# Expert-gather start-up: filler matmuls around the routing step, gathers split into high and low token parts, and one low-token split moved after the first pick

A Trainium2 kernel in raw Bass, reviewed for correctness before it was run.

## The reference

~~~python
import math
import jax, jax.numpy as jnp
from jax import lax
import numpy as np
D_MODEL = 1024
BATCH = 1
SEQ = 256
DEPTH = 1
MLA_HEADS = 8
MLA_Q_RANK = 384
MLA_KV_RANK = 256
MLA_NOPE = 64
MLA_ROPE = 32
MLA_V = 64
MLA_SCALE = 1.0 / math.sqrt(MLA_NOPE + MLA_ROPE)
ROPE_THETA = 10000.0
FOX_HEADS = 8
FOX_DIM = 64
FOX_SCALE = 1.0 / math.sqrt(FOX_DIM)
D_FF = 2816
CONV_WIDTH = 3
BLOCK_Q = 128
EPS = 1e-6
N_ADA = 6
IN_SPLITS = (
    MLA_Q_RANK,
    MLA_KV_RANK,
    MLA_ROPE,
    FOX_HEADS * FOX_DIM,
    FOX_HEADS * FOX_DIM,
    FOX_HEADS * FOX_DIM,
    FOX_HEADS,
    D_MODEL,
    D_MODEL,
)
D_IN = sum(IN_SPLITS)
IN_OFFSETS = tuple(int(v) for v in np.cumsum(IN_SPLITS)[:-1])
def rmsnorm(x, g):
    xf = x.astype(jnp.float32)
    y = xf * lax.rsqrt(jnp.mean(xf * xf, axis=-1, keepdims=True) + EPS)
    return (y * g.astype(jnp.float32)).astype(x.dtype)
def rope(x, positions):
    r = x.shape[-1]
    inv_freq = ROPE_THETA ** (-jnp.arange(0, r, 2, dtype=jnp.float32) / r)
    ang = positions.astype(jnp.float32)[..., None] * inv_freq
    cos = jnp.cos(ang)[:, :, None, :]
    sin = jnp.sin(ang)[:, :, None, :]
    xf = x.astype(jnp.float32)
    x1, x2 = xf[..., : r // 2], xf[..., r // 2:]
    out = jnp.concatenate([x1 * cos - x2 * sin, x2 * cos + x1 * sin], axis=-1)
    return out.astype(x.dtype)
def causal_block_attention(q, k, v, scale, log_cum=None):
    b, s, h, dk = q.shape
    nb = s // BLOCK_Q
    idx = jnp.arange(nb)
    qb = q.reshape(b, nb, BLOCK_Q, h, dk).transpose(1, 0, 2, 3, 4)
    key_pos = jnp.arange(s)
    if log_cum is not None:
        f_keys = log_cum.transpose(0, 2, 1)
        fb = log_cum.reshape(b, nb, BLOCK_Q, h).transpose(1, 0, 2, 3)
        xs = (idx, qb, fb)
    else:
        xs = (idx, qb)
    def one_block(args):
        i, qi = args[0], args[1]
        logits = jnp.einsum('bqhd,bkhd->bhqk', qi, k,
                            preferred_element_type=jnp.float32) * scale
        if log_cum is not None:
            fi = args[2].transpose(0, 2, 1)
            logits = logits + (fi[..., :, None] - f_keys[:, :, None, :])
        q_pos = i * BLOCK_Q + jnp.arange(BLOCK_Q)
        mask = key_pos[None, :] <= q_pos[:, None]
        logits = jnp.where(mask[None, None], logits, -jnp.inf)
        p = jax.nn.softmax(logits, axis=-1)
        return jnp.einsum('bhqk,bkhd->bqhd', p.astype(v.dtype), v)
    out = lax.map(one_block, xs)
    return out.transpose(1, 0, 2, 3, 4).reshape(b, s, h, v.shape[-1])
def hybrid_mixer(h, positions, w_in, q_norm_g, w_uq, kv_norm_g, w_ukv, b_forget,
                 w_o_mla, w_o_fox, w_out):
    b, s, _ = h.shape
    proj = h @ w_in
    cq, ckv, k_rope, fq, fk, fv, f_logit, g_mla, g_fox = jnp.split(proj, IN_OFFSETS, axis=-1)
    q = (rmsnorm(cq, q_norm_g) @ w_uq).reshape(b, s, MLA_HEADS, MLA_NOPE + MLA_ROPE)
    q_nope, q_rope = q[..., :MLA_NOPE], q[..., MLA_NOPE:]
    kv = (rmsnorm(ckv, kv_norm_g) @ w_ukv).reshape(b, s, MLA_HEADS, MLA_NOPE + MLA_V)
    k_nope, v_mla = kv[..., :MLA_NOPE], kv[..., MLA_NOPE:]
    q_rope = rope(q_rope, positions)
    k_rope = rope(k_rope[:, :, None, :], positions)
    q_mla = jnp.concatenate([q_nope, q_rope], axis=-1)
    k_mla = jnp.concatenate(
        [k_nope, jnp.broadcast_to(k_rope, (b, s, MLA_HEADS, MLA_ROPE))], axis=-1)
    o_mla = causal_block_attention(q_mla, k_mla, v_mla, MLA_SCALE).reshape(b, s, MLA_HEADS * MLA_V)
    log_f = jax.nn.log_sigmoid(f_logit.astype(jnp.float32) + b_forget.astype(jnp.float32))
    f_cum = jnp.cumsum(log_f, axis=1)
    o_fox = causal_block_attention(
        fq.reshape(b, s, FOX_HEADS, FOX_DIM), fk.reshape(b, s, FOX_HEADS, FOX_DIM),
        fv.reshape(b, s, FOX_HEADS, FOX_DIM), FOX_SCALE, f_cum).reshape(b, s, FOX_HEADS * FOX_DIM)
    y = jax.nn.sigmoid(g_mla) * (o_mla @ w_o_mla) + jax.nn.sigmoid(g_fox) * (o_fox @ w_o_fox)
    return y @ w_out
def conv_ffn(h, w_up, conv_w, conv_b, w_down):
    s = h.shape[1]
    u = h @ w_up
    up = jnp.pad(u, ((0, 0), (CONV_WIDTH - 1, 0), (0, 0)))
    u = conv_b + sum(conv_w[j] * up[:, j:j + s] for j in range(CONV_WIDTH))
    gate, val = u[..., :D_FF], u[..., D_FF:]
    return (jax.nn.silu(gate) * val) @ w_down
def modulate(hn, shift, scale):
    return hn * (1.0 + scale[:, None, :]) + shift[:, None, :]
def first_inputs(seed: int = 0) -> dict:
    key = jax.random.key(seed)
    ks = jax.random.split(key, 24)
    nrm = lambda k, shape, fan: jax.random.normal(k, shape, jnp.float32) * (fan ** -0.5)
    L = DEPTH
    x = jax.random.normal(ks[0], (BATCH, SEQ, D_MODEL), jnp.float32)
    c = jax.random.normal(ks[1], (BATCH, D_MODEL), jnp.float32)
    offsets = jax.random.randint(ks[2], (BATCH, 1), 0, 4096, dtype=jnp.int32)
    positions = offsets + jnp.arange(SEQ, dtype=jnp.int32)[None, :]
    return {
        "x": x,
        "c": c,
        "positions": positions,
        "w_ada": 0.5 * nrm(ks[3], (L, D_MODEL, N_ADA * D_MODEL), D_MODEL),
        "b_ada": 0.01 * jax.random.normal(ks[4], (L, N_ADA * D_MODEL), jnp.float32),
        "norm_mix_g": 1.0 + 0.1 * jax.random.normal(ks[5], (L, D_MODEL), jnp.float32),
        "w_in": nrm(ks[6], (L, D_MODEL, D_IN), D_MODEL),
        "q_norm_g": 1.0 + 0.1 * jax.random.normal(ks[7], (L, MLA_Q_RANK), jnp.float32),
        "w_uq": nrm(ks[8], (L, MLA_Q_RANK, MLA_HEADS * (MLA_NOPE + MLA_ROPE)), MLA_Q_RANK),
        "kv_norm_g": 1.0 + 0.1 * jax.random.normal(ks[9], (L, MLA_KV_RANK), jnp.float32),
        "w_ukv": nrm(ks[10], (L, MLA_KV_RANK, MLA_HEADS * (MLA_NOPE + MLA_V)), MLA_KV_RANK),
        "b_forget": jax.random.uniform(ks[11], (L, FOX_HEADS), jnp.float32, 1.0, 6.0),
        "w_o_mla": nrm(ks[12], (L, MLA_HEADS * MLA_V, D_MODEL), MLA_HEADS * MLA_V),
        "w_o_fox": nrm(ks[13], (L, FOX_HEADS * FOX_DIM, D_MODEL), FOX_HEADS * FOX_DIM),
        "w_out": nrm(ks[14], (L, D_MODEL, D_MODEL), D_MODEL),
        "norm_ffn_g": 1.0 + 0.1 * jax.random.normal(ks[15], (L, D_MODEL), jnp.float32),
        "w_up": nrm(ks[16], (L, D_MODEL, 2 * D_FF), D_MODEL),
        "conv_w": nrm(ks[17], (L, CONV_WIDTH, 2 * D_FF), CONV_WIDTH),
        "conv_b": 0.01 * jax.random.normal(ks[18], (L, 2 * D_FF), jnp.float32),
        "w_down": nrm(ks[19], (L, D_FF, D_MODEL), D_FF),
        "norm_final_g": 1.0 + 0.1 * jax.random.normal(ks[20], (D_MODEL,), jnp.float32),
    }
def first_block(x, c, positions, w_ada, b_ada, norm_mix_g, w_in, q_norm_g, w_uq, kv_norm_g,
              w_ukv, b_forget, w_o_mla, w_o_fox, w_out, norm_ffn_g, w_up, conv_w, conv_b,
              w_down, norm_final_g):
    c_act = jax.nn.silu(c)
    for l in range(DEPTH):
        ada = c_act @ w_ada[l] + b_ada[l]
        sh_m, sc_m, g_m, sh_f, sc_f, g_f = jnp.split(ada, N_ADA, axis=-1)
        h = modulate(rmsnorm(x, norm_mix_g[l]), sh_m, sc_m)
        mix = hybrid_mixer(h, positions, w_in[l], q_norm_g[l], w_uq[l], kv_norm_g[l], w_ukv[l],
                           b_forget[l], w_o_mla[l], w_o_fox[l], w_out[l])
        x = x + g_m[:, None, :] * mix
        h = modulate(rmsnorm(x, norm_ffn_g[l]), sh_f, sc_f)
        x = x + g_f[:, None, :] * conv_ffn(h, w_up[l], conv_w[l], conv_b[l], w_down[l])
    return rmsnorm(x, norm_final_g)
D_MIX = D_MODEL
D_CONV = D_MIX // 2
D_ATTN = D_MIX - D_CONV
CONV_GROUPS = 8
HEAD_DIM = 64
V_DIM = 2 * HEAD_DIM
N_HEADS = D_ATTN // V_DIM
Q_WIDTH = N_HEADS * 2 * HEAD_DIM
D_IN_2 = 3 * D_CONV + 2 * Q_WIDTH + N_HEADS * V_DIM
Q_BLOCK = 128
N_EXPERT_GROUPS = 4
EXPERTS_PER_GROUP = 8
TOP_K = 2
D_EXPERT = D_MODEL // 2
def rms_norm(x, g):
    xf = x.astype(jnp.float32)
    y = xf * lax.rsqrt(jnp.mean(xf * xf, axis=-1, keepdims=True) + EPS)
    return (y * g.astype(jnp.float32)).astype(x.dtype)
def lambda_init(layer_idx):
    return 0.8 - 0.6 * math.exp(-0.3 * layer_idx)
def causal_depthwise_conv(u, w):
    K = w.shape[0]
    S = u.shape[1]
    up = jnp.pad(u, ((0, 0), (K - 1, 0), (0, 0)))
    y = up[:, 0:S, :] * w[0]
    for k in range(1, K):
        y = y + up[:, k:k + S, :] * w[k]
    return y
def short_conv_group(xc, b_gate, c_gate, conv_w, conv_out_g):
    y = b_gate * causal_depthwise_conv(c_gate * xc, conv_w)
    Bsz, S, _ = y.shape
    yg = y.reshape(Bsz, S, CONV_GROUPS, D_CONV // CONV_GROUPS)
    yg = rms_norm(yg, jnp.ones((D_CONV // CONV_GROUPS,), y.dtype))
    return yg.reshape(Bsz, S, D_CONV) * conv_out_g.astype(y.dtype)
def diff_attention_group(q, k, v, q_norm_g, k_norm_g, lq1, lk1, lq2, lk2, subln_g, lam_init):
    Bsz, S, _ = q.shape
    q = rms_norm(q.reshape(Bsz, S, N_HEADS, 2, HEAD_DIM), q_norm_g) * (HEAD_DIM ** -0.5)
    k = rms_norm(k.reshape(Bsz, S, N_HEADS, 2, HEAD_DIM), k_norm_g)
    v = v.reshape(Bsz, S, N_HEADS, V_DIM)
    qT = q.transpose(0, 2, 3, 1, 4)
    kT = k.transpose(0, 2, 3, 1, 4)
    vT = v.transpose(0, 2, 1, 3)
    lam = (jnp.exp(jnp.sum(lq1.astype(jnp.float32) * lk1.astype(jnp.float32)))
           - jnp.exp(jnp.sum(lq2.astype(jnp.float32) * lk2.astype(jnp.float32)))
           + lam_init)
    key_pos = jnp.arange(S)
    n_blocks = S // Q_BLOCK
    def one_block(i):
        start = i * Q_BLOCK
        qb = lax.dynamic_slice_in_dim(qT, start, Q_BLOCK, axis=3)
        s = jnp.einsum('bhcqd,bhckd->bhcqk', qb, kT).astype(jnp.float32)
        q_pos = start + jnp.arange(Q_BLOCK)
        mask = key_pos[None, :] <= q_pos[:, None]
        s = jnp.where(mask, s, -jnp.inf)
        p = jax.nn.softmax(s, axis=-1)
        a = (p[:, :, 0] - lam * p[:, :, 1]).astype(vT.dtype)
        return jnp.einsum('bhqk,bhkv->bqhv', a, vT)
    out = lax.map(one_block, jnp.arange(n_blocks))
    out = out.transpose(1, 0, 2, 3, 4).reshape(Bsz, S, N_HEADS, V_DIM)
    out = rms_norm(out, subln_g) * (1.0 - lam_init)
    return out.reshape(Bsz, S, D_ATTN)
def hierarchical_moe(h, w_router_group, w_router_expert, w_gate, w_up, w_down):
    T = h.shape[0]
    G, E = N_EXPERT_GROUPS, EXPERTS_PER_GROUP
    p_group = jax.nn.softmax(jnp.einsum('td,dg->tg', h, w_router_group).astype(jnp.float32), axis=-1)
    g_idx = jnp.argmax(p_group, axis=-1)
    g_gate = jnp.max(p_group, axis=-1)
    logits_e = jnp.einsum('td,de->te', h, w_router_expert).astype(jnp.float32).reshape(T, G, E)
    logits_sel = jnp.take_along_axis(logits_e, g_idx[:, None, None], axis=1)[:, 0]
    top_vals, top_idx = lax.top_k(logits_sel, TOP_K)
    top_w = jax.nn.softmax(top_vals, axis=-1)
    exp_w = jnp.sum(jax.nn.one_hot(top_idx, E, dtype=jnp.float32) * top_w[..., None], axis=1)
    comb = (jax.nn.one_hot(g_idx, G, dtype=jnp.float32)[:, :, None]
            * exp_w[:, None, :] * g_gate[:, None, None]).astype(h.dtype)
    y = jnp.zeros_like(h)
    for g in range(G):
        hg = jnp.einsum('td,edf->tef', h, w_gate[g])
        hu = jnp.einsum('td,edf->tef', h, w_up[g])
        act = jax.nn.silu(hg) * hu * comb[:, g, :, None]
        y = y + jnp.einsum('tef,efd->td', act, w_down[g])
    return y
def second_inputs(seed: int = 0) -> dict:
    key = jax.random.key(seed)
    ks = jax.random.split(key, 20)
    f32 = jnp.float32
    G, E, F = N_EXPERT_GROUPS, EXPERTS_PER_GROUP, D_EXPERT
    def nrm(k, shape, scale):
        return jax.random.normal(k, shape, f32) * scale
    return {
        "x": nrm(ks[0], (BATCH, SEQ, D_MODEL), 1.0),
        "attn_norm_g": 1.0 + nrm(ks[1], (DEPTH, D_MODEL), 0.02),
        "w_in": nrm(ks[2], (DEPTH, D_MODEL, D_IN_2), D_MODEL ** -0.5),
        "conv_w": nrm(ks[3], (DEPTH, CONV_WIDTH, D_CONV), CONV_WIDTH ** -0.5),
        "conv_out_g": 1.0 + nrm(ks[4], (DEPTH, D_CONV), 0.02),
        "q_norm_g": 1.0 + nrm(ks[5], (DEPTH, HEAD_DIM), 0.02),
        "k_norm_g": 1.0 + nrm(ks[6], (DEPTH, HEAD_DIM), 0.02),
        "lambda_q1": nrm(ks[7], (DEPTH, HEAD_DIM), 0.1),
        "lambda_k1": nrm(ks[8], (DEPTH, HEAD_DIM), 0.1),
        "lambda_q2": nrm(ks[9], (DEPTH, HEAD_DIM), 0.1),
        "lambda_k2": nrm(ks[10], (DEPTH, HEAD_DIM), 0.1),
        "attn_subln_g": 1.0 + nrm(ks[11], (DEPTH, V_DIM), 0.02),
        "w_out": nrm(ks[12], (DEPTH, D_MIX, D_MODEL), D_MIX ** -0.5),
        "ffn_norm_g": 1.0 + nrm(ks[13], (DEPTH, D_MODEL), 0.02),
        "w_router_group": nrm(ks[14], (DEPTH, D_MODEL, G), D_MODEL ** -0.5),
        "w_router_expert": nrm(ks[15], (DEPTH, D_MODEL, G * E), D_MODEL ** -0.5),
        "w_exp_gate": nrm(ks[16], (DEPTH, G, E, D_MODEL, F), D_MODEL ** -0.5),
        "w_exp_up": nrm(ks[17], (DEPTH, G, E, D_MODEL, F), D_MODEL ** -0.5),
        "w_exp_down": nrm(ks[18], (DEPTH, G, E, F, D_MODEL), F ** -0.5),
    }
def second_block(x, attn_norm_g, w_in, conv_w, conv_out_g, q_norm_g, k_norm_g,
              lambda_q1, lambda_k1, lambda_q2, lambda_k2, attn_subln_g, w_out,
              ffn_norm_g, w_router_group, w_router_expert, w_exp_gate, w_exp_up, w_exp_down):
    Bsz, S, D = x.shape
    split_points = [D_CONV, 2 * D_CONV, 3 * D_CONV,
                    3 * D_CONV + Q_WIDTH, 3 * D_CONV + 2 * Q_WIDTH]
    h = x
    for l in range(DEPTH):
        lam_init = lambda_init(l)
        hn = rms_norm(h, attn_norm_g[l])
        proj = jnp.einsum('bsd,de->bse', hn, w_in[l])
        xc, b_gate, c_gate, q, k, v = jnp.split(proj, split_points, axis=-1)
        y_conv = short_conv_group(xc, b_gate, c_gate, conv_w[l], conv_out_g[l])
        y_attn = diff_attention_group(q, k, v, q_norm_g[l], k_norm_g[l],
                                      lambda_q1[l], lambda_k1[l], lambda_q2[l], lambda_k2[l],
                                      attn_subln_g[l], lam_init)
        mix = jnp.concatenate([y_conv, y_attn], axis=-1)
        h = h + jnp.einsum('bse,ed->bsd', mix, w_out[l])
        hn2 = rms_norm(h, ffn_norm_g[l]).reshape(Bsz * S, D)
        y_ffn = hierarchical_moe(hn2, w_router_group[l], w_router_expert[l],
                                 w_exp_gate[l], w_exp_up[l], w_exp_down[l])
        h = h + y_ffn.reshape(Bsz, S, D)
    return h
def setup_inputs(seed=0):
    out = dict(first_inputs(seed))
    for name, value in second_inputs(seed + 1).items():
        if name != "x":
            out[name + "_2"] = value
    return out
def reference(
    x, c, positions, w_ada, b_ada, norm_mix_g, w_in, q_norm_g, w_uq, kv_norm_g, w_ukv, b_forget,
    w_o_mla, w_o_fox, w_out, norm_ffn_g, w_up, conv_w, conv_b, w_down, norm_final_g,
    attn_norm_g_2, w_in_2, conv_w_2, conv_out_g_2, q_norm_g_2, k_norm_g_2, lambda_q1_2,
    lambda_k1_2, lambda_q2_2, lambda_k2_2, attn_subln_g_2, w_out_2, ffn_norm_g_2,
    w_router_group_2, w_router_expert_2, w_exp_gate_2, w_exp_up_2, w_exp_down_2,
):
    x = first_block(
        x, c, positions, w_ada, b_ada, norm_mix_g, w_in, q_norm_g, w_uq, kv_norm_g, w_ukv,
        b_forget, w_o_mla, w_o_fox, w_out, norm_ffn_g, w_up, conv_w, conv_b, w_down,
        norm_final_g,
    )
    return second_block(
        x, attn_norm_g_2, w_in_2, conv_w_2, conv_out_g_2, q_norm_g_2, k_norm_g_2, lambda_q1_2,
        lambda_k1_2, lambda_q2_2, lambda_k2_2, attn_subln_g_2, w_out_2, ffn_norm_g_2,
        w_router_group_2, w_router_expert_2, w_exp_gate_2, w_exp_up_2, w_exp_down_2,
    )
_drawn_inputs = setup_inputs
def setup_inputs(seed=0):
    import zlib
    import numpy as np
    out = dict(_drawn_inputs(seed))
    spreads = {}
    factors = {'q_norm_g': 3.365,
     'kv_norm_g': 2.671,
     'conv_b': 3.641,
     'q_norm_g_2': 2.728,
     'k_norm_g_2': 3.502,
     'lambda_k2_2': 3.998,
     'conv_out_g_2': 11.115,
     'attn_subln_g_2': 12.358,
     'ffn_norm_g_2': 5.17}
    for name, (base, spread) in spreads.items():
        noise = np.random.default_rng([zlib.crc32(name.encode()), seed]).standard_normal(out[name].shape)
        drawn = base * np.exp(spread * noise) if base else spread * noise
        out[name] = __import__('jax').numpy.asarray(drawn.astype(out[name].dtype))
    for name, factor in factors.items():
        out[name] = (out[name] * factor).astype(out[name].dtype)
    return out
~~~

## The kernel before

This version passed the check below.

Parts that the change does not touch are left out, as marked.

~~~python
import math
from contextlib import ExitStack
import numpy as np
import concourse.bass as bass
from concourse import mybir
F32 = mybir.dt.float32
F32R = mybir.dt.float32r
I32 = mybir.dt.int32
ALU = mybir.AluOpType
ACT = mybir.ActivationFunctionType
AX_X = mybir.AxisListType.X
P = 128
SEQ = 256
TT = SEQ // P
D = 1024
KD = D // P
EPS = 1e-6
NEG = -1e30
Q_RANK, KV_RANK, ROPE = 384, 256, 32
HEADS = 8
NOPE, VDIM, FOXD = 64, 64, 64
QK = NOPE + ROPE
HALF = ROPE // 2
ATT = HEADS * VDIM
MLA_SCALE = 1.0 / math.sqrt(QK)
FOX_SCALE = 1.0 / math.sqrt(FOXD)
D_FF = 2816
FT = D_FF // P
CONV_W = 3
D_CONV = 512
N_HEADS2, HEAD2, V2 = 4, 64, 128
LAM_INIT = 0.8 - 0.6 * math.exp(0.0)
GROUPS, EPG, D_EXP = 4, 8, 512
EXPERTS = GROUPS * EPG
CAP = 64
PER_IT = 4
UP_A = 6
TURNS = EXPERTS // PER_IT
LG = GROUPS + EXPERTS
PAIRS = EXPERTS // 2
UNIT = 8 * D_EXP
FIRST_BANKS = (3, 1, 6, 7)
UNITS = 10
PER_PAIR = 6
PER_PASS = PER_PAIR * PAIRS
Y_PASS = 4 * PAIRS + 2
E_PASS = 2 * PAIRS + 1
SLOT = 8 * 512
RING1 = 3
CHUNK = 2 * 512
CHUNKS = 4
EARLY, TAIL = 7, 8
ROW = {}
# ... lines 54 to 63 left out
N_COLS = _at
XT_BASE = {1: 0, 2: KD, 4: 3 * KD}
SQ_BASE = {0: 0, 1: KD, 2: 2 * KD}
IN_BASE = {0: 0, 1: KD, 3: 2 * KD}
SH_M, SC_M, G_M, SH_F, SC_F, G_F = (i * KD for i in range(6))
# ... lines 69 to 159 left out
def build(nc, t, out):
    ctx = ExitStack()
    sems = {}
    def S(name):
        if name not in sems:
            sems[name] = ctx.enter_context(nc.semaphore(name))
        return sems[name]
    def sb(name, shape, dt=F32):
        return ctx.enter_context(nc.sbuf_tensor(name, shape, dt))
    with ctx:
        ps = ctx.enter_context(nc.psum_tensor("ps", [P, 8, 512], F32))
# ... lines 171 to 174 left out
        with nc.sbuf_tensor("wl", [P, CHUNKS, CHUNK], F32R) as wl:
            pass
        slot6 = sb("slot6", [P, SLOT])
        with nc.sbuf_tensor("wh", [P, CHUNKS, CHUNK], F32R) as wh:
# ... lines 179 to 181 left out
        with nc.sbuf_tensor("hL", [P, KD, SEQ], F32R) as hL, nc.sbuf_tensor("hH", [P, KD, SEQ], F32R) as hH:
            pass
        slot7 = sb("slot7", [P, 2 * KD * SEQ])
        with nc.sbuf_tensor("under_y0", [P, 8 * SEQ], F32), nc.sbuf_tensor("y_tok0", [P, D], F32) as y_tok0:
            pass
        aH = sb("aH", [P, 12, SEQ], F32R)
        with nc.sbuf_tensor("under_y1", [P, 8 * SEQ], F32), nc.sbuf_tensor("y_tok1", [P, D], F32) as y_tok1:
# ... lines 189 to 191 left out
        with nc.sbuf_tensor("eH", [P, D], F32R) as eH, nc.sbuf_tensor("eL", [P, D], F32R) as eL, \
                nc.sbuf_tensor("pick1", [P, TT, 2 * P], F32R) as pick1, nc.sbuf_tensor("pick0", [P, TT, 2 * P], F32R) as pick0:
# ... lines 194 to 196 left out
        with nc.sbuf_tensor("under_pickT", [P, 1536], F32), nc.sbuf_tensor("pickT", [P, SEQ], F32R) as pickT:
# ... lines 198 to 243 left out
        CKQ = Q_RANK + KV_RANK + ROPE
# ... lines 245 to 323 left out
        W = {k: t[k] for k in t}
        items, n_chunk, base_loaded, _ = dense_items()
        IT = {it["name"]: it for it in items}
# ... lines 327 to 331 left out
        GATE_STEPS = [a for a in range(2 * HEADS) if a % 4 != 2]
# ... lines 333 to 337 left out
        UNIT_RING = {3: "bg", 5: "w2o_attn", 7: "w2o_conv"}
# ... lines 339 to 473 left out
        def _(act):
# ... lines 475 to 786 left out
            for i in range(4):
                hf, tt = divmod(i, 2)
                cs = slice(512 * hf, 512 * hf + 512)
                act.wait_ge(S("res_turned"), i + 1)
                nc.scalar.activation(hnH[:, tt, cs], ps[:, 4 + 2 * tt + hf, :], ACT.Copy).then_inc(S("hn_high"), 1)
                nc.scalar.activation(y_tok[tt][:, cs], ps[:, 4 + 2 * tt + hf, :], ACT.Copy).then_inc(S("y_sum"), 1)
            act.wait_ge(S("y_sum"), 4)
            for tt in range(TT):
                if tt:
                    act.wait_ge(S("row_sq"), 1)
                nc.scalar.activation(wc[:, 0:D], y_tok[tt][:], ACT.Square, accum_out=ssq[:, tt:tt + 1]).then_inc(S("row_sq"), 1)
            def gather_out(turn, i, bank):
                act.wait_ge(S("gathered"), turn * 4 + (i + 1))
                for kk in range(2):
                    g2 = ROW["ffn_g2"] + 2 * i + kk
# ... lines 802 to 859 left out
        def _(pe):
            def mm(o_, l, r, start, stop):
                return nc.tensor.matmul(o_, l, r, start=start, stop=stop, skip_group_check=True)
            def chunk(name, ci, xh, xl, by_token, banks=None, first=True, last=True, ready=None, between=None):
                it = IT[name]
                n = it["n"]
# ... lines 866 to 869 left out
                for kk in range(kn):
# ... lines 871 to 878 left out
                    if by_token:
                        for tt in range(TT):
# ... lines 881 to 883 left out
                            mm(o_, xl[:, k, ts], h, False, False)
                            ins = mm(o_, xh[:, k, ts], l, False, sp_)
                    else:
                        for m in range(n // P):
                            cs = slice(m * P, m * P + P)
                            o_ = ps[:, b0 + m // 2, 256 * (m % 2):256 * (m % 2) + 256]
                            mm(o_, h[:, cs], xh[:, k, :], st and m % 2 == 0, False)
                            mm(o_, h[:, cs], xl[:, k, :], False, False)
                            ins = mm(o_, l[:, cs], xh[:, k, :], False, sp_)
                ins.then_inc(S("chunk_used"), 1)
            def linear(name, xh, xl, by_token, banks=None, first=True, last=True, ready=None):
                for ci in range(len(IT[name]["chunks"])):
                    chunk(name, ci, xh, xl, by_token, banks, first, last, ready)
            def ada_part(third, i):
                it = IT[f"ada{third}{i}"]
# ... lines 899 to 917 left out
            def turn_cols(i, c0, n):
                pe.wait_ge(S("ada_row"), i)
                for c in range(c0, c0 + n, P):
                    ins = nc.tensor.transpose(ps[:, 6, c:c + P], ada_row[:, c:c + P], ident[:])
                ins.then_inc(S("ada_turned"), 1)
            def ada_turn(n):
                pe.wait_ge(S("ada_row"), n)
                for s in range(4):
                    ins = nc.tensor.transpose(ps[:, 6, s * P:s * P + P], ada_row[:, s * P:s * P + P], ident[:])
                ins.then_inc(S("ada_turned"), 1)
            def norm_totals(n, bank, k0=0, k1=KD):
                rows_n = 2 if n == 2 else 1
                for k in range(k0, k1):
                    pe.wait_ge(S("norm_sq"), SQ_BASE[n] + k + 1)
                    for tt in range(TT):
                        ins = mm(ps[:, bank, rows_n * tt:rows_n * tt + rows_n], n_sq[:, k, tt * P:tt * P + P],
                                 gain_sq[:, k, :] if n == 2 else ones[:, 0:1], k == 0 and tt == 0, k == KD - 1)
                if k1 == KD:
                    ins.then_inc(S("norm_sum"), 1)
            def norm_spread(ready, count, src, bank, c0=0):
                pe.wait_ge(S(ready), count)
                for tt in range(TT):
                    ins = mm(ps[:, bank, c0 + tt * P:c0 + tt * P + P], src[:, tt:tt + 1].to_broadcast([P, P]), ident[:],
                             c0 == 0 and tt == 0, True)
                ins.then_inc(S("norm_bc"), 1)
            pe.wait_ge(S("consts"), 1)
            pe.wait_ge(S("c_steps"), 1)
            for k in range(KD):
                ins = mm(ps[:, 2 + k // 4, P * (k % 4):P * (k % 4) + P], cact[:, k:k + 1].to_broadcast([P, P]), ident[:],
                         k % 4 == 0, True)
            ins.then_inc(S("c_steps"), 1)
# ... lines 949 to 953 left out
            def keep_warm(n):
                for _ in range(n):
                    mm(ps[:, IT["cq"]["acc"], 0:P], ones, ident[:], True, True)
            turn_cols(1, 0, 256)
            ada_cols("shift0", 256)
# ... lines 959 to 977 left out
            for j in range(5):
                for tt in range(TT):
                    src = cqkv[:, tt, j * P:j * P + P]
                    ins = nc.tensor.transpose(ps[:, 4 + j // 2, 256 * (j % 2) + P * tt:256 * (j % 2) + P * tt + P], src, ident[:])
                if j % 2 or j == 4:
                    ins.then_inc(S("lat_turned"), 1)
# ... lines 984 to 988 left out
            mm(ps[:, 6, 256:264], tri, logf[:, 0, :], False, True)
            mm(ps[:, 6, 264:272], ones, logf[:, 0, :], False, False)
            mm(ps[:, 6, 264:272], tri, logf[:, 1, :], False, True).then_inc(S("f_cum"), 1)
            for r in (0, 64):
# ... lines 993 to 1007 left out
            for i in range(4):
                for src, bank, sem, free in ((q_tok, 4, "q_turned", "qT_out"), (k_tok, 6, "k_turned", "kT_out")):
                    if i >= 2:
                        pe.wait_ge(S(free), i - 1)
                    for hh in range(2):
                        for tt in range(TT):
                            c0 = 256 * hh + P * tt
                            ins = nc.tensor.transpose(ps[0:QK, bank + i % 2, c0:c0 + P], src[:, tt, 2 * i + hh, :], ident[:])
                    ins.then_inc(S(sem), 1)
            def fox_scores(a):
                if a >= 2:
                    pe.wait_ge(S("att_in"), a)
                for tt, (c0, n) in enumerate(((0, P), (P, 2 * P))):
# ... lines 1021 to 1023 left out
                    for i in range(2):
                        r = slice(64 * i, 64 * i + HEADS)
                        ins = mm(ps[:, 2 + i, c0:c0 + n], ident[r, 64 * i + a + i:64 * i + a + i + 1].to_broadcast([HEADS, P]),
                                 nFT[r, 0:n], False, True)
                        if tt == 1:
# ... lines 1029 to 1038 left out
            def turn(a):
# ... lines 1040 to 1042 left out
                for i, c0 in enumerate((0, P, 2 * P)):
                    ins = nc.tensor.transpose(ps[:, 4, i * P:i * P + P], prob_of(a)[:, c0:c0 + P], ident[:])
                ins.then_inc(S("att_turned"), 1)
            def values(a):
# ... lines 1047 to 1057 left out
            def gate_chunk(i):
                if i and i % 4 == 0:
                    pe.wait_ge(S("gate_out"), 2 * (i // 4) + 2)
                chunk(f"g{1 + i // 4}", i % 4, hH, hL, False)
# ... lines 1062 to 1096 left out
            for m in range(4):
                o_ = ps[:, it["acc"] + m // 2, 256 * (m % 2):256 * (m % 2) + 256]
                for kk in range(2):
                    h = wh[:, c % CHUNKS, kk * it["n"] + m * P:kk * it["n"] + m * P + P]
                    l = wl[:, c % CHUNKS, kk * it["n"] + m * P:kk * it["n"] + m * P + P]
                    mm(o_, h, hH[:, 6 + kk, :], False, False)
                    mm(o_, h, hL[:, 6 + kk, :], False, False)
                    ins = mm(o_, l, hH[:, 6 + kk, :], False, kk == 1)
                if m == 1:
                    ins.then_inc(S("wo_bank"), 1)
# ... lines 1107 to 1127 left out
            for m in range(KD):
                o_ = ps[:, 4 + m // 2, 256 * (m % 2):256 * (m % 2) + 256]
                for kk in range(2):
                    h = wh[:, (it["c0"] + kk) % CHUNKS, m * P:m * P + P]
                    l = wl[:, (it["c0"] + kk) % CHUNKS, m * P:m * P + P]
                    mm(o_, h, aH[:, 8 + kk, :], False, False)
                    mm(o_, h, aL[:, 8 + kk, :], False, False)
                    ins = mm(o_, l, aH[:, 8 + kk, :], False, kk == 1)
                    if m == KD - 1:
                        ins.then_inc(S("chunk_used"), 1)
                if m % 2 and m < KD - 1:
                    ins.then_inc(S("down_bank"), 1)
            in_2 = ("norm_in", [IN_BASE[3] + k + 1 for k in range(KD)])
# ... lines 1141 to 1154 left out
            chunk("xc", 0, hH, hL, False)
            def turn_in(src, bank, sem):
                for i in range(2):
                    for hh in range(2):
                        for tt in range(TT):
                            h = 2 * i + hh
                            ins = nc.tensor.transpose(ps[:, bank + i, 256 * hh + P * tt:256 * hh + P * tt + P],
                                                      src[:, tt, h * P:h * P + P], ident[:])
                    ins.then_inc(S(sem), 1)
            chunk("xc", 1, hH, hL, False)
            pe.wait_ge(S("v2_out"), 2)
            pe.wait_ge(S("lam_steps"), 1)
            mm(ps[:, 0, 0:2], ones, lam[:, 0:2], True, True).then_inc(S("lam_steps"), 1)
            pe.wait_ge(S("qn"), 1)
            pe.wait_ge(S("r12_out"), 1)
# ... lines 1170 to 1184 left out
            def turn2(h):
# ... lines 1186 to 1188 left out
                for i, c0 in enumerate((0, P, 2 * P)):
                    ins = nc.tensor.transpose(ps[:, 4, i * P:i * P + P], prob_of(N1 + 2 * h)[:, c0:c0 + P], ident[:])
                ins.then_inc(S("diff_turned"), 1)
            def turn_o2(h):
# ... lines 1193 to 1195 left out
                for tt in range(TT):
                    ins = nc.tensor.transpose(ps[:, 5 - h % 2, P * tt:P * tt + P], o2[:, tt, h * P:h * P + P], ident[:])
                ins.then_inc(S("o2_turned"), 1)
            def values2(h):
# ... lines 1200 to 1239 left out
            for m in (4, 5, 6, 7, 0, 1, 2, 3):
                if m == 0:
                    pe.wait_ge(S("cy_ready"), 2)
                cs = slice(m * P, m * P + P)
                o_ = ps[:, m // 2, 256 * (m % 2):256 * (m % 2) + 256]
                mm(o_, wh[:, c % CHUNKS, cs], aH[:, 4, :], m % 2 == 0, False)
                mm(o_, wh[:, c % CHUNKS, cs], aL[:, 4, :], False, False)
                ins = mm(o_, wl[:, c % CHUNKS, cs], aH[:, 4, :], False, False)
            ins.then_inc(S("chunk_used"), 1)
            o_in = ("mix_low", [1, 2, 3, 4])
# ... lines 1250 to 1253 left out
            for tt in range(TT):
                for m in range(4):
                    c0 = 8 * tt + 2 * m
                    ins = mm(ps[:, 6, c0:c0 + 2], csq[:, m, tt * P:tt * P + P], half_ind[:], tt == 0 and m == 0, True)
            ins.then_inc(S("cv_sum"), 1)
            turn_o2(3)
            chunk("w2o_attn", 2, aH[:, 4:8], aL[:, 4:8], False, 0, True, False, o_in)
            pe.wait_ge(S("cv_rstd"), 1)
            for m in range(4):
                for tt in range(TT):
                    for g in range(2):
                        c0 = 8 * tt + 2 * m + g
                        ins = mm(ps[64 * g:64 * g + 64, 6 + m // 2, 256 * (m % 2) + P * tt:256 * (m % 2) + P * tt + P],
                                 rstd[:, c0:c0 + 1].to_broadcast([P, 64]), ident[:], tt == 0 and m % 2 == 0, True)
            ins.then_inc(S("cv_bc"), 1)
            chunk("w2o_attn", 3, aH[:, 4:8], aL[:, 4:8], False, 0, True, False, o_in)
            for ci in range(3):
                chunk("w2o_conv", ci, aH, aL, False, 0, False, True, ("mix_low", [5, 6, 7, 8]))
            def router(k):
                pe.wait_ge(S("xT_ready"), XT_BASE[4] + max(k + 1, 2))
                for tt in range(TT):
                    ins = mm(lg[:, tt, :], xT[:, k, tt * P:tt * P + P], wr[:, k, :], k == 0 and tt == 0, k == KD - 1)
                return ins
            def turn_res(i):
                hf, tt = divmod(i, 2)
                for j in range(4):
                    ins = nc.tensor.transpose(ps[:, 4 + 2 * tt + hf, j * P:j * P + P],
                                              xT[:, 4 * hf + j, tt * P:tt * P + P], ident[:])
                ins.then_inc(S("res_turned"), 1)
            pe.wait_ge(S("router_scaled"), 1)
            pe.wait_ge(S("mixF"), 4)
            it = IT["w2o_conv"]
            c = it["c0"] + 3
            pe.wait_ge(S("chunk_low"), c + 1)
            pe.wait_ge(S("mix_low"), 8)
            for m in range(KD):
                cs = slice(m * P, m * P + P)
                o_ = ps[:, m // 2, 256 * (m % 2):256 * (m % 2) + 256]
                mm(o_, wh[:, c % CHUNKS, cs], aH[:, 3, :], False, False)
                mm(o_, wh[:, c % CHUNKS, cs], aL[:, 3, :], False, False)
                ins = mm(o_, wl[:, c % CHUNKS, cs], aH[:, 3, :], False, True)
                if m % 2:
                    ins.then_inc(S("chunk_used" if m == KD - 1 else "w2o_bank"), 1)
                if m in (3, 5):
                    router(m - 3)
                    router(m - 2)
            for k in range(4, KD):
                ins = router(k)
            ins.then_inc(S("logits"), 1)
            for i in range(4):
                turn_res(i)
            pe.wait_ge(S("sel"), 1)
            s0, s1 = (sel[:, tt].rearrange("p g e -> p (g e)") for tt in range(TT))
            mm(ps[:, 2, 0:32], tri_r, s0, True, True)
            mm(ps[:, 2, 32:64], ones_r, s0, False, False)
            mm(ps[:, 2, 32:64], tri_r, s1, False, True)
            mm(ps[0:1, 2, 64:96], ones_r[:, 0:1], s0, False, False)
            mm(ps[0:1, 2, 64:96], ones_r[:, 0:1], s1, False, True).then_inc(S("places"), 1)
            def gather(parity, i, bank):
                pick = pick_in[parity]
                for kk in range(2):
                    k = 2 * i + kk
                    o_ = ps[:, bank, 256 * kk:256 * kk + 256]
                    for tt in range(TT):
                        mm(o_, hnH[:, tt, k * P:k * P + P], pick[:, tt, :], kk == 0 and tt == 0, False)
                        ins = mm(o_, hnL[:, tt, k * P:k * P + P], pick[:, tt, :], False, tt == TT - 1)
                ins.then_inc(S("gathered"), 1)
            def slots_of(parity, r, pair):
                pick = pick_in[parity].bitcast(F32)
                for tt in range(TT):
                    mm(ps[:, 5, 256:259], pick[:, tt, P * r:P * r + P], comb[:, tt, pair, :], tt == 0, tt == TT - 1)
                for tt in range(TT):
                    ins = nc.tensor.transpose(ps[:, 5, P * tt:P * tt + P], pick[:, tt, P * r:P * r + P], ident[:])
                ins.then_inc(S("pick_turned"), 1)
            def gate_or_up(p, part, q):
                for half in range(2):
                    u = PER_PAIR * q + 2 * part + half
                    pe.wait_ge(*unit_loaded(u, p))
                    w = unit(u)
                    for kk in range(4):
                        k = 4 * half + kk
                        if part == 0 and q % 2 == 0 and k % 2 == 0:
                            pe.wait_ge(S("xg_out"), p * (4 * TURNS) + (2 * q + k // 2 + 1))
                        for j in range(2):
                            c0 = 64 * (2 * (q % 2) + j)
                            ins = mm(ps[64 * j:64 * j + 64, part, :], xg[:, k, c0:c0 + 64],
                                     w[:, 2048 * j + 512 * kk:2048 * j + 512 * kk + 512], k == 0, k == KD - 1)
                    ins.then_inc(S("unit_used"), 1)
            def put(tt, c0, n, bank):
                mm(ps[:, bank, 0:n], pickT[:, P * tt:P * tt + P], eH[:, c0:c0 + n], True, False)
                mm(ps[:, bank, 0:n], pickT[:, P * tt:P * tt + P], eL[:, c0:c0 + n], False, True).then_inc(S("e_put"), 1)
            pe.wait_ge(S("npass_ready"), 1)
            n = pe.value_load(npass[0:1, 0:1], min_val=1, max_val=SEQ // CAP)
            with pe.Fori(0, n) as p:
                pe.wait_ge(S("pick_half"), p * (2 * TURNS) + 2)
                for i in range(4):
                    if i % 2 == 0:
                        pe.wait_ge(S("hn_low"), i + 2)
                    gather(0, i, FIRST_BANKS[i])
                for q in range(PAIRS):
                    pair = p * PAIRS + q
                    turn, parity = p * TURNS + (q // 2 + 1), (q // 2 + 1) % 2
                    y_sum = p * Y_PASS + 4 * q
                    filled = q % 2 and q < PAIRS - 1
                    gate_or_up(p, 0, q)
                    if q == 0:
                        pe.wait_ge(S("sel"), 2)
                        slots_of(0, 0, 0)
                    gate_or_up(p, 1, q)
                    def put_last(half):
                        for i in (range(0, 2), range(2, 4))[half]:
                            hf, tt = divmod(i, 2)
                            put(tt, 512 * hf, 512, (3, 4, 6, 7)[i])
                    if q:
                        pe.wait_ge(S("e_low"), p * E_PASS + 2 * q)
                        pe.wait_ge(S("pickT_out"), pair)
                        if q >= 2:
                            pe.wait_ge(S("y_sum"), y_sum)
                        put_last(0)
                        if filled:
                            put_last(1)
                    pe.wait_ge(S("e_act"), pair + 1)
                    for f in range(4):
                        ins = nc.tensor.transpose(ps[:, 2, f * P:f * P + P], eact[:, f * P:f * P + P], ident[:])
                    ins.then_inc(S("e_turned"), 1)
                    if q and not filled:
                        put_last(1)
                    if filled:
                        pe.wait_ge(S("pickT_out"), pair + 1)
                        pe.wait_ge(S("pick_half"), turn * 2 + 2)
                        slots_of(parity, 0, q + 1)
                        for i in range(2):
                            pe.wait_ge(S("y_sum"), y_sum + (i + 3))
                            gather(parity, i, 6 + i)
                    for hf in range(2):
                        u = PER_PAIR * q + 4 + hf
                        if hf == 0:
                            pe.wait_ge(S("e_actT"), pair + 1)
# ... lines 1392 to 1401 left out
                        ins.then_inc(S("unit_used"), 1)
                        if q % 2 == 0 and hf == 0:
                            pe.wait_ge(S("pickT_out"), pair + 1)
                            slots_of((q // 2) % 2, 1, q + 1)
                        if filled:
                            pe.wait_ge(S("xg_out"), turn * 4 + (hf + 1))
                            gather(parity, 2 + hf, 6 + hf)
                for quarter in range(2):
                    if quarter == 0:
# ... lines 1411 to 1431 left out
        def _(dve):
            chain = [0]
            V = nc.vector
# ... lines 1435 to 1448 left out
            def mean_sq(dst, src, width, sem):
                V.tensor_scalar(dst, src, 1.0 / width, EPS, ALU.mult, ALU.add).then_inc(S(sem), 1)
            def norm_mean(n, count, bank):
                rows_n = 2 if n == 2 else 1
                dve.wait_ge(S("norm_sum"), count)
                cols = ps[:, bank, 0:rows_n * TT].rearrange("p (t r) -> p r t", t=TT)
                mean_sq(ms[:, 0:TT], cols[:, 0, :], D, "norm_ms")
                return cols
            def norm_apply(n, bc, scale, shift, between=None):
                def low(k):
# ... lines 1459 to 1465 left out
                for k in range(KD):
                    V.scalar_tensor_tensor(out=n_t[:, k, :], in0=xT[:, k, :], scalar=scale[:, k:k + 1], in1=bc,
                                           op0=ALU.mult, op1=ALU.mult).then_inc(S("norm_t"), 1)
                    if k >= 2:
                        low(k - 2)
                    if k == 4 and between is not None:
                        between()
                low(KD - 2)
# ... lines 1474 to 1525 left out
            def cols_out(i, c0, n, name, at):
# ... lines 1527 to 1529 left out
                m = 4 * (n // P)
                return V.tensor_tensor(adaT[:, at:at + m].rearrange("p (q s) -> p q s", q=4),
                                       ps[:, 6, c0:c0 + n].rearrange("p (s q r) -> p q s r", s=n // P, q=4)[:, :, :, 0],
                                       colT[:, ROW["b_ada"] + at:ROW["b_ada"] + at + m].rearrange("p (q s) -> p q s", q=4),
# ... lines 1534 to 1692 left out
            for a in range(N1):
# ... lines 1694 to 1696 left out
                if a in GATE_STEPS:
                    split_gate(split, GATE_STEPS.index(a) + CHUNKS - 1)
                if a >= 3 and a % 2 == 1:
                    o_low((a - 3) // 2)
            split("of1", 1)
# ... lines 1702 to 1737 left out
            for i in range(2):
                if i == 0:
                    done("wo0")
                for j in range(4):
                    if i and j == 0:
                        dve.wait_ge(S("wo_bank"), 1)
                    elif i and j == 2:
                        done("wo1")
                    residual(4 * i + j, ps[:, IT[f"wo{i}"]["acc"] + j // 2, 256 * (j % 2):256 * (j % 2) + 256],
# ... lines 1747 to 1963 left out
                V.tensor_tensor(aL[:, m, :], cy[:, m, :], aH[:, m, :].bitcast(F32), ALU.subtract).then_inc(S("mix_low"), 1)
            split("w2o_conv", 2)
            V.tensor_copy(eL[:, 640:640 + 2 * P], tri_ones[:]).then_inc(S("mixF"), 1)
            for m in range(KD):
                if m == KD - 2:
                    done("w2o_conv")
                elif m % 2 == 0:
                    dve.wait_ge(S("w2o_bank"), m // 2 + 1)
                V.tensor_tensor(xT[:, m, :], ps[:, m // 2, 256 * (m % 2):256 * (m % 2) + 256], xT[:, m, :], ALU.add)\
                    .then_inc(S("xT_ready"), 1)
            def low_tokens(i):
                hf, tt = divmod(i, 2)
                cs = slice(512 * hf, 512 * hf + 512)
                dve.wait_ge(S("hn_high"), i + 1)
                dve.wait_ge(S("y_sum"), i + 1)
                V.tensor_tensor(hnL[:, tt, cs], y_tok[tt][:, cs], hnH[:, tt, cs].bitcast(F32), ALU.subtract)\
                    .then_inc(S("hn_low"), 1)
            gl = lg[:, :, 0:GROUPS]
            def wide(v, n):
                return v.unsqueeze(2).to_broadcast([P, TT, n])
            dve.wait_ge(S("logits"), 1)
            link(V.tensor_reduce(gmax, gl, AX_X, ALU.max))
            link(V.tensor_tensor(gtmp, gl, wide(gmax, GROUPS), ALU.is_equal))
            link(V.tensor_tensor(gtmp, gtmp, desc[:, 0:GROUPS].unsqueeze(1).to_broadcast([P, TT, GROUPS]), ALU.mult))
            link(V.tensor_reduce(wm, gtmp, AX_X, ALU.max))
            link(V.tensor_tensor(goh, gtmp, wide(wm, GROUPS), ALU.is_equal))
            gw = goh.unsqueeze(3).to_broadcast([P, TT, GROUPS, EPG])
            link(V.tensor_tensor(gprod, lg[:, :, GROUPS:LG].rearrange("p t (g e) -> p t g e", g=GROUPS), gw, ALU.mult))
            link(V.tensor_reduce(lsel, gprod.rearrange("p t g e -> p t e g"), AX_X, ALU.add))
            link(V.tensor_tensor(beats, lsel.unsqueeze(2).to_broadcast([P, TT, EPG, EPG]),
                                 lsel.unsqueeze(3).to_broadcast([P, TT, EPG, EPG]), ALU.is_gt))
            link(V.tensor_tensor(beats, beats, later[:].unsqueeze(1).to_broadcast([P, TT, EPG, EPG]), ALU.mult))
            V.tensor_reduce(lost, beats, AX_X, ALU.add)
            link(V.tensor_reduce(kept, beats.rearrange("p t a b -> p t b a"), AX_X, ALU.add))
            link(V.scalar_tensor_tensor(out=lost, in0=lost, scalar=float(EPG - 2), in1=kept, op0=ALU.add, op1=ALU.subtract))
            desc_b = desc[:].unsqueeze(1).to_broadcast([P, TT, EPG])
            link(V.tensor_tensor(etmp, lost, desc_b, ALU.is_lt))
            V.tensor_tensor(sel, etmp.unsqueeze(2).to_broadcast([P, TT, GROUPS, EPG]), gw, ALU.mult).then_inc(S("sel"), 1)
            V.tensor_tensor(gtmp, gl, wide(gmax, GROUPS), ALU.subtract).then_inc(S("g_shift"), 1)
            for i in range(2):
                low_tokens(i)
            dve.wait_ge(S("places"), 1)
            for tt in range(TT):
                ins = V.tensor_tensor(posm[:, tt, 0:EXPERTS], ps[:, 2, 32 * tt:32 * tt + 32],
                                      sel[:, tt].rearrange("p g e -> p (g e)").bitcast(F32), ALU.mult)
            link(ins)
            link(V.tensor_reduce(npass_f[0:1, 0:1], ps[0:1, 2, 64:96], AX_X, ALU.max))
            link(V.tensor_scalar(npass[0:1, 1:2], npass_f[0:1, 0:1], float(CAP - 1), None, ALU.add))
            V.tensor_scalar(npass[0:1, 0:1], npass[0:1, 1:2], int(math.log2(CAP)), None, ALU.arith_shift_right)\
                .then_inc(S("npass_ready"), 1)
            def pick_tokens(e0, parity):
                for tt in range(TT):
                    V.tensor_tensor(pick_in[parity][:, tt, :].rearrange("p (e s) -> p e s", e=PER_IT),
                                    slot_no[:].unsqueeze(1).to_broadcast([P, PER_IT, CAP]),
                                    posm[:, tt, e0:e0 + PER_IT].unsqueeze(2).to_broadcast([P, PER_IT, CAP]), ALU.is_equal)\
                        .then_inc(S("pick_half"), 1)
            pick_tokens(0, 0)
            for i in range(2, 4):
                low_tokens(i)
            dve.wait_ge(S("row_sq"), 2)
            mean_sq(ms[:, 0:TT], ssq[:, 0:TT], D, "norm_ms")
            V.scalar_tensor_tensor(out=oh1, in0=lost, scalar=2.0, in1=desc_b, op0=ALU.add, op1=ALU.is_equal)
            link(V.scalar_tensor_tensor(out=oh2, in0=lost, scalar=1.0, in1=desc_b, op0=ALU.add, op1=ALU.is_equal))
            V.tensor_reduce(m1, lsel, AX_X, ALU.max)
            link(V.tensor_tensor(l2, oh2, lsel, ALU.mult))
            link(V.tensor_reduce(m2, l2, AX_X, ALU.add))
            V.tensor_tensor(ed, m2, m1, ALU.subtract).then_inc(S("e_shift"), 1)
            dve.wait_ge(S("norm_rstd"), 5)
            for tt in range(TT):
                V.tensor_copy(comb[:, tt, :, 2], rstd[:, tt:tt + 1].to_broadcast([P, PAIRS]))
            dve.wait_ge(S("g_exp"), 1)
            link(V.tensor_reduce(gsum, gexp, AX_X, ALU.add))
            link(V.reciprocal(ggate, gsum))
            link(V.tensor_tensor(ggate, ggate, rstd[:, 0:TT], ALU.mult))
            dve.wait_ge(S("e_exp"), 1)
            link(V.tensor_scalar(w1, ed_e, 1.0, None, ALU.add))
            link(V.reciprocal(w1, w1))
            link(V.tensor_tensor(w2, ed_e, w1, ALU.mult))
            V.tensor_tensor(oh1, oh1, wide(w1, EPG), ALU.mult)
            link(V.tensor_tensor(oh2, oh2, wide(w2, EPG), ALU.mult))
            link(V.tensor_tensor(oh1, oh1, oh2, ALU.add))
            link(V.tensor_tensor(oh1, oh1, wide(ggate, EPG), ALU.mult))
            for tt in range(TT):
                ins = V.tensor_tensor(comb[:, tt].rearrange("p (g a) c -> p g a c", g=GROUPS)[:, :, :, 0:2],
                                      oh1[:, tt].rearrange("p (a c) -> p a c", c=2).unsqueeze(1)
                                      .to_broadcast([P, GROUPS, EPG // 2, 2]),
                                      goh[:, tt].unsqueeze(2).unsqueeze(3).to_broadcast([P, GROUPS, EPG // 2, 2]), ALU.mult)
            ins.then_inc(S("sel"), 1)
            dve.wait_ge(S("y_sum"), 4)
            dve.wait_ge(S("npass_ready"), 1)
            n = dve.value_load(npass[0:1, 0:1], min_val=1, max_val=SEQ // CAP)
            with dve.Fori(0, n) as p:
                def add_put(at, tt, c0, n, bank):
                    v = y_tok[tt][:, c0:c0 + n]
                    dve.wait_ge(S("e_put"), p * Y_PASS + (at + 1))
                    dve.wait_ge(S("y_sum"), p * Y_PASS + (at + 1))
                    V.tensor_tensor(v, v, ps[:, bank, 0:n], ALU.add).then_inc(S("y_sum"), 1)
                def low_out(at, c0, n, bank):
                    dve.wait_ge(S("e_high"), p * E_PASS + (at + 1))
                    cs = slice(c0, c0 + n)
                    V.tensor_tensor(eL[:, cs], ps[:, bank, 0:n], eH[:, cs].bitcast(F32), ALU.subtract).then_inc(S("e_low"), 1)
                for q in range(PAIRS):
                    pair = p * PAIRS + q
# ... lines 2067 to 2071 left out
                    if q:
                        for i in range(4):
                            hf, tt = divmod(i, 2)
                            add_put(4 * q - 4 + i, tt, 512 * hf, 512, (3, 4, 6, 7)[i])
                    if q % 2 == 0 and q < PAIRS - 2:
                        turn = q // 2 + 1
                        dve.wait_ge(S("pick_turned"), pair + 1)
# ... lines 2079 to 2092 left out
def kernel(**inputs):
# ... lines 2094 to 2097 left out
    def flat(name):
        if name == "w_ada_T":
            return given["w_ada"].reshape(given["w_ada"].shape[-2:]).T
        return given[name].reshape(given[name].shape[-2:])
    def by_row(a, width=P):
        return np.ascontiguousarray(a).reshape(-1, width)
    lam_rows = np.zeros((4, P), np.float32)
    for j, name in enumerate(("lambda_q1_2", "lambda_k1_2", "lambda_q2_2", "lambda_k2_2")):
# ... lines 2106 to 2108 left out
    rows += [by_row(np.tile(given[name].reshape(-1), 2)) for name in ("q_norm_g_2", "k_norm_g_2")]
    rows += [lam_rows, by_row(given["conv_w"]), by_row(given["conv_b"]), by_row(given["c"])]
    router = np.concatenate([flat("w_router_group_2"), flat("w_router_expert_2")], axis=1).reshape(KD, P, LG)
    cols = np.concatenate([np.concatenate(rows, axis=0).T, np.tile(given["b_forget"].reshape(1, HEADS), (P, 1)),
# ... lines 2113 to 2130 left out
    t = {name: nc.dram_tensor(name, a.shape, mybir.dt.from_np(a.dtype), kind="ExternalInput").ap() for name, a in feeds.items()}
    out = nc.dram_tensor("out", (SEQ, D), F32, kind="ExternalOutput").ap()
    build(nc, t, out)
    nc.finalize()
    res = run_bass_kernel_spmd(nc, [feeds], core_ids=[0])
    return res.results[0]["out"].reshape(1, SEQ, D)
~~~

## The change

The change shortens the stretch between the router logits and the first expert matmuls. Filler matmuls into PSUM bank 3 keep the PE array busy while VectorE works out the selection and the slot numbers. Each gather is split into a part over the high tokens `hnH` and a part over the low remainder `hnL`, so the first pass can begin on the high tokens before all of `hnL` exists. On VectorE, only `low_tokens(0)` stays ahead of the slot work, so that `pick_tokens(0, 0)` finishes earlier.

~~~diff
--- before.py
+++ after.py
@@ -1301,24 +1301,31 @@
                 ins = router(k)
             ins.then_inc(S("logits"), 1)
             for i in range(4):
                 turn_res(i)
+            def stay_awake(n):
+                for _ in range(n):
+                    mm(ps[:, 3, 0:P], ones, ident[:], True, True)
+            stay_awake(6)
             pe.wait_ge(S("sel"), 1)
             s0, s1 = (sel[:, tt].rearrange("p g e -> p (g e)") for tt in range(TT))
             mm(ps[:, 2, 0:32], tri_r, s0, True, True)
             mm(ps[:, 2, 32:64], ones_r, s0, False, False)
             mm(ps[:, 2, 32:64], tri_r, s1, False, True)
             mm(ps[0:1, 2, 64:96], ones_r[:, 0:1], s0, False, False)
             mm(ps[0:1, 2, 64:96], ones_r[:, 0:1], s1, False, True).then_inc(S("places"), 1)
-            def gather(parity, i, bank):
+            stay_awake(7)
+            def gather_part(parity, i, bank, tokens, first):
                 pick = pick_in[parity]
                 for kk in range(2):
                     k = 2 * i + kk
-                    o_ = ps[:, bank, 256 * kk:256 * kk + 256]
                     for tt in range(TT):
-                        mm(o_, hnH[:, tt, k * P:k * P + P], pick[:, tt, :], kk == 0 and tt == 0, False)
-                        ins = mm(o_, hnL[:, tt, k * P:k * P + P], pick[:, tt, :], False, tt == TT - 1)
-                ins.then_inc(S("gathered"), 1)
+                        ins = mm(ps[:, bank, 256 * kk:256 * kk + 256], tokens[:, tt, k * P:k * P + P], pick[:, tt, :],
+                                 first and kk == 0 and tt == 0, not first and tt == TT - 1)
+                return ins
+            def gather(parity, i, bank):
+                gather_part(parity, i, bank, hnH, True)
+                gather_part(parity, i, bank, hnL, False).then_inc(S("gathered"), 1)
             def slots_of(parity, r, pair):
                 pick = pick_in[parity].bitcast(F32)
                 for tt in range(TT):
                     mm(ps[:, 5, 256:259], pick[:, tt, P * r:P * r + P], comb[:, tt, pair, :], tt == 0, tt == TT - 1)
@@ -1345,12 +1352,14 @@
             pe.wait_ge(S("npass_ready"), 1)
             n = pe.value_load(npass[0:1, 0:1], min_val=1, max_val=SEQ // CAP)
             with pe.Fori(0, n) as p:
                 pe.wait_ge(S("pick_half"), p * (2 * TURNS) + 2)
-                for i in range(4):
-                    if i % 2 == 0:
-                        pe.wait_ge(S("hn_low"), i + 2)
-                    gather(0, i, FIRST_BANKS[i])
+                for two in (range(0, 2), range(2, 4)):
+                    for i in two:
+                        gather_part(0, i, FIRST_BANKS[i], hnH, True)
+                    pe.wait_ge(S("hn_low"), two[1] + 1)
+                    for i in two:
+                        gather_part(0, i, FIRST_BANKS[i], hnL, False).then_inc(S("gathered"), 1)
                 for q in range(PAIRS):
                     pair = p * PAIRS + q
                     turn, parity = p * TURNS + (q // 2 + 1), (q // 2 + 1) % 2
                     y_sum = p * Y_PASS + 4 * q
@@ -1999,10 +2008,9 @@
             desc_b = desc[:].unsqueeze(1).to_broadcast([P, TT, EPG])
             link(V.tensor_tensor(etmp, lost, desc_b, ALU.is_lt))
             V.tensor_tensor(sel, etmp.unsqueeze(2).to_broadcast([P, TT, GROUPS, EPG]), gw, ALU.mult).then_inc(S("sel"), 1)
             V.tensor_tensor(gtmp, gl, wide(gmax, GROUPS), ALU.subtract).then_inc(S("g_shift"), 1)
-            for i in range(2):
-                low_tokens(i)
+            low_tokens(0)
             dve.wait_ge(S("places"), 1)
             for tt in range(TT):
                 ins = V.tensor_tensor(posm[:, tt, 0:EXPERTS], ps[:, 2, 32 * tt:32 * tt + 32],
                                       sel[:, tt].rearrange("p g e -> p (g e)").bitcast(F32), ALU.mult)
@@ -2017,9 +2025,9 @@
                                     slot_no[:].unsqueeze(1).to_broadcast([P, PER_IT, CAP]),
                                     posm[:, tt, e0:e0 + PER_IT].unsqueeze(2).to_broadcast([P, PER_IT, CAP]), ALU.is_equal)\
                         .then_inc(S("pick_half"), 1)
             pick_tokens(0, 0)
-            for i in range(2, 4):
+            for i in range(1, 4):
                 low_tokens(i)
             dve.wait_ge(S("row_sq"), 2)
             mean_sq(ms[:, 0:TT], ssq[:, 0:TT], D, "norm_ms")
             V.scalar_tensor_tensor(out=oh1, in0=lost, scalar=2.0, in1=desc_b, op0=ALU.add, op1=ALU.is_equal)
~~~

## The check

The check is the build for the chip, then a run in the instruction-level simulator with its race detector on. The run must end, and the outputs must be finite and agree with the reference within bounds. The ways it can end:

A. it passes
B. a data race: two accesses to the same memory (SBUF, PSUM or DRAM) that nothing orders, a PSUM bank conflict among them
C. a semaphore race: a wait that different increments can meet, or an increment or clear that is not ordered with a wait and can change what the wait sees
D. deadlock or hang: instructions wait on each other for ever, whether the build finds the cycle, the simulator stops, or the run times out
E. NaN or inf turns up in an output or on the way
F. wrong values: finite, but they differ from the reference by more than the check allows
G. a read of memory that was never written or still holds another tile's data, or an access out of bounds
H. the build refuses the kernel: no space, an operand or instruction that the hardware rules do not allow, or a check of the builder such as low-precision accumulation
I. the chip stops the program with an error

## The review, before the run

**hnH, the place that deserves the least trust.** ScalarE writes `hnH` in four steps with `i = 0..3` and `hf, tt = divmod(i, 2)`. Step 0 writes `hnH[:, 0, 0:512]`, step 1 `hnH[:, 1, 0:512]`, and steps 2 and 3 the upper 512 columns for tt 0 and 1. Each step raises `hn_high` by one.

The PE never waits on `hn_high`. It used to be covered through `pe.wait_ge(S("hn_low"), i + 2)`, because `low_tokens(i)` waits for `hn_high >= i + 1`. That wait stood before every matmul of the pair, both `hnH` and `hnL`.

Now `gather_part(0, i, FIRST_BANKS[i], hnH, True)` runs before the wait on `hn_low`. In trip 0 the only waits ahead of it are `sel >= 1`, `npass_ready >= 1` and `pick_half >= 2`, all raised by VectorE. Before `pick_tokens(0, 0)`, VectorE now runs only `low_tokens(0)`, which proves `hn_high >= 1` and `y_sum >= 1`. Its other waits there on another engine are `logits` and `places`, both from the PE.

- First pair: `gather_part(0, 0, 3, hnH, True)` loops over both tt. At tt = 1 it reads `hnH[:, 1, 0:128]`, written by ScalarE step 1. That needs `hn_high >= 2`, but only 1 is proved. Nothing orders the write and the read.
- Second pair: the `hnH` parts for i = 2 and 3 read columns 512 to 1023, so they need `hn_high >= 4`. The PE has passed only `hn_low >= 2`, which proves 2.

Leaving `low_tokens(1)` early would have saved the first pair but not the second.

**PSUM banks 6 and 7.** `turn_res` fills bank `4 + 2 * tt + hf`: 4, 6, 5, 7 for i = 0..3. ScalarE reads each bank twice, for `hnH` and for `y_tok`. The second pair writes banks 6 and 7 with start set. Bank 6 is covered, since `hn_low >= 2` implies `y_sum >= 2`. Bank 7 is read at step 3 and needs `y_sum >= 4`, which is proved only by `hn_low >= 4`, now waited for after the write. This is a second unordered pair, a PE write against a ScalarE read of one bank.

By rough timing ScalarE probably finishes its eight copies before the picks are ready, so values may come out right. A detector that goes by semaphores should still report the pair. The Fori loops are per engine with counts that grow with `p`, and no visible barrier helps.

**Bank 3, fillers.** The last other user is VectorE's residual add for m = 6 and 7. `router(7)` waits for `xT_ready >= 24 + 8`, so those reads are done. The next write is the PE's own gather with start set. Safe.

**Banks 0 and 2.** `lg` appears to live in bank 0, and `places` is in bank 2. The fillers touch neither.

**Filler operands.** `ones` and `ident` are used the same way by `keep_warm`. Whether `ones` is reused late lies in omitted lines; this is a small doubt.

**Accumulation flags.** Each bank gets one start, at kk = 0 and tt = 0 of the high part. The kk = 1 columns find cleared bits and overwrite. The low part adds, and stop falls on its last tt. Reordering high and low changes only the rounding order.

**Counts.** `gathered` still rises once per i, four per turn. `hn_low` still reaches 4, and the thresholds 2 and 4 from `two[1] + 1` are reachable. Later trips find them already met.

**Deadlock.** `low_tokens(1..3)` wait only on ScalarE, which waits on `res_turned`, raised before the PE's wait for `sel`. There is no cycle.

**hnL.** Each low part follows the correct `hn_low` threshold. Later gathers inside the loop come after `hn_low >= 4`. Safe.

A 6%, B 87%, C 1%, D 1%, E 1%, F 1%, G 2%, H 1%, I 0%.

Forecast: B.

## The result

The version failed with a data race.

~~~text
RaceCondition: Single-core race (core 0)
READ(aH) without proper synchronization with prior op WRITE(aH) which is Activation instruction #444, but this READ is only synchronized with Activation instructions through #443.
Prior Instruction I-1714 : ACT Activation wait:S[res_turned]>=2 out=[dt.float32r@aH_set+1024:[[3072, 128], [1, 512]]] in=[dt.float32@ps_set+3072:[[4096, 128], [1, 512]], 0, 1, 0] func=ActivationFunctionType.Copy  update:S[hn_high]++1
Current Instruction I-6695 :  PE Matmult out=[dt.float32@ps_set+1536:[[4096, 128], [1, 256]]] in=[dt.float32r@pick0_set+256:[[512, 128], [1, 256]], dt.float32r@aH_set+1024:[[3072, 128], [1, 128]]] start_tensor_calc=False stop_tensor_calc=False tile_size=(128, 128) tile_position=(0, 0) 
~~~

## The repair

A later version passed the same check. Against the failing version:

~~~diff
--- before.py
+++ after.py
@@ -1348,18 +1348,20 @@
                     ins.then_inc(S("unit_used"), 1)
             def put(tt, c0, n, bank):
                 mm(ps[:, bank, 0:n], pickT[:, P * tt:P * tt + P], eH[:, c0:c0 + n], True, False)
                 mm(ps[:, bank, 0:n], pickT[:, P * tt:P * tt + P], eL[:, c0:c0 + n], False, True).then_inc(S("e_put"), 1)
             pe.wait_ge(S("npass_ready"), 1)
             n = pe.value_load(npass[0:1, 0:1], min_val=1, max_val=SEQ // CAP)
             with pe.Fori(0, n) as p:
                 pe.wait_ge(S("pick_half"), p * (2 * TURNS) + 2)
                 for two in (range(0, 2), range(2, 4)):
+                    pe.wait_ge(S("hn_high"), two[1] + 1)
+                    pe.wait_ge(S("y_sum"), two[1] + 1)
                     for i in two:
                         gather_part(0, i, FIRST_BANKS[i], hnH, True)
                     pe.wait_ge(S("hn_low"), two[1] + 1)
                     for i in two:
                         gather_part(0, i, FIRST_BANKS[i], hnL, False).then_inc(S("gathered"), 1)
                 for q in range(PAIRS):
                     pair = p * PAIRS + q
                     turn, parity = p * TURNS + (q // 2 + 1), (q // 2 + 1) % 2
                     y_sum = p * Y_PASS + 4 * q
~~~

## Why

**The fault.** The diff moves the high-token half of each gather ahead of the wait that used to cover it. In the version before, `pe.wait_ge(S("hn_low"), i + 2)` stood in front of every matmul of a pair. `low_tokens(i)` on VectorE waits for `hn_high` and `y_sum` at `i + 1`. Reaching `hn_low` 2 or 4 therefore also proved that ScalarE had finished that many copy steps.

In the failing version, `gather_part(0, i, FIRST_BANKS[i], hnH, True)` runs first and `pe.wait_ge(S("hn_low"), two[1] + 1)` comes after it. What the PE has passed by then is `pick_half` at 2 and the earlier waits. Of the four `low_tokens` calls, the same diff leaves only `low_tokens(0)` ahead of `pick_tokens(0, 0)`, so of ScalarE's four copy steps `pick_half` proves only step 0.

**The message, counted out.** ScalarE's loop issues two copies per step, `hnH` then `y_tok`.

- The prior instruction waits for `res_turned` at 2, so it is step i = 1.
- Its source `ps_set+3072` is 3072 / 512 = bank 6, which is `4 + 2 * tt + hf` for tt = 1, hf = 0. Its target offset 1024 is one row of D = 1024, so it is `hnH[:, 1, 0:512]`, which lies in the storage named `aH`.
- It is #444, so #443 is the `y_tok` copy of step 0. That is as far as `hn_high >= 1` and `y_sum >= 1` reach.
- The matmul writes 1536 / 512 = bank 3, the first entry of `FIRST_BANKS`, in columns 0 to 255. It reads `pick0` at 256 (tt = 1) and 128 columns of `aH` at 1024, with start false. That is i = 0, kk = 0, tt = 1 of the high part.

The matmul needs step 1 and is ordered only after step 0. Its tt = 0 predecessor reads step 0's data and was in order.

**The repair.** `pe.wait_ge(S("hn_high"), two[1] + 1)` orders the reported pair on the counter that the write itself raises. It waits for 2 before the first pair, whose columns 0 to 511 come from steps 0 and 1. It waits for 4 before the second pair, whose columns come from steps 2 and 3. This is a real ordering on the writer's own counter, not a way of silencing the check.

`pe.wait_ge(S("y_sum"), two[1] + 1)` serves another pair of accesses. The second pair's start matmul for i = 3 overwrites bank 7, which ScalarE step 3 still reads for `y_tok` after its `hnH` copy. `hn_high` at 4 does not cover that last read, but `y_sum` at 4 does. For the first pair, banks 3 and 1 are not among the sources of these copies, so with `hn_high` at 2 in place no access in the lines shown needs `y_sum` at 2. By the tool's counting `y_sum` at 2 would cover the reported write as well, since step 1's `y_tok` copy follows #444 (not run).

In the first trip, `y_sum` can reach 4 only through ScalarE, because `add_put` needs `e_put` from later PE work. In later trips both thresholds are already met.

`stay_awake`, the split into `gather_part` and the new place of `low_tokens(1)` stay in the passing version. The moved call helped expose the first pair. Keeping it early would have ordered that pair but not the second (not run).

**Not settled.** The tool stopped at its first report, so the second pair's `hnH` read and the bank 7 overlap rest on the code. No run has one of the two new waits without the other, and none shows whether the values came out wrong.

## On a chip

The code puts no order between ScalarE's write and the PE's read, so a late ScalarE would let the PE multiply old bytes of `aH`, and nothing in the code would show it. The Trainium skill's page "Trainium Architecture — The Big Picture" calls unsynchronised access by independent engines a real hazard, and its page "PSUM — Partial Sum Buffer" says a TensorE write meeting a ScalarE read in one bank and quadrant raises an error, which bank 7 would risk. Whether the timing would ever hit is not shown.

## The review in hindsight

The review forecast B and named the cause. The deciding step was to ask what the moved wait had proved beyond its own name: "`low_tokens(i)` waits for `hn_high >= i + 1`", so the PE had been ordered after ScalarE only through VectorE.

It then counted the new proof in numbers: "That needs `hn_high >= 2`, but only 1 is proved." The tool's pair is that one: step 1's copy into `hnH[:, 1, 0:512]`, and the tt = 1 matmul into bank 3. "Through #443" is the single step that `low_tokens(0)` proves.

The review also separated the `hnH` read from the bank 7 overwrite. The repair adds one wait for each, which agrees with that reading, although no run reported bank 7.

## What to carry to other kernels

When a wait is moved past part of the work it guarded, list everything it proved through the engine that raises it, not only the buffer in its name. Here a wait on `hn_low` also stood for `hn_high` and `y_sum`, and the early matmuls then needed waits on the writer's own counters. Moving work on the middle engine, as with `low_tokens(1)`, can also shrink what its later increments prove, so recount each threshold after such a move.
